# A change to a kernel

A Trainium2 kernel in raw Bass for eight cores. Each change is traced through the code before it is run; then its result is given, and at the end why.

## The inputs

From the reference program:

~~~python
D_MODEL = 1024
BATCH = 8
SEQ = 4096
DEPTH = 2
N_A = DEPTH // 2
N_B = DEPTH - N_A
CONV_WIDTH = 3
N_HEADS = 16
HEAD_DIM = D_MODEL // N_HEADS
D_FF = -(-8 * D_MODEL // (3 * 256)) * 256
Q_BLOCK = 128
N_MOD = 6
LN_EPS = 1e-5
DEEPNORM_ALPHA = (2.0 * DEPTH) ** 0.25
DEEPNORM_BETA = (8.0 * DEPTH) ** -0.25
def setup_inputs(seed: int = 0) -> dict:
    key = jax.random.key(seed)
    ks = jax.random.split(key, 24)
    D, F, H = D_MODEL, D_FF, N_HEADS
    nrm = lambda k, shape, scale: jax.random.normal(k, shape, jnp.float32) * scale
    return {
        "x": nrm(ks[0], (BATCH, SEQ, D), 1.0),
        "c": nrm(ks[1], (BATCH, D), 1.0),
        "w_ada": nrm(ks[2], (DEPTH, D, N_MOD * D), 0.5 * D ** -0.5),
        "b_ada": nrm(ks[3], (DEPTH, N_MOD * D), 0.02),
        "conv_w_in": nrm(ks[4], (N_A, D, 3 * D), D ** -0.5),
        "conv_w": nrm(ks[5], (N_A, CONV_WIDTH, D), CONV_WIDTH ** -0.5),
        "conv_w_out": nrm(ks[6], (N_A, D, D), DEEPNORM_BETA * D ** -0.5),
        "w_ada_kv": nrm(ks[7], (D, 2 * D), 0.5 * D ** -0.5),
        "b_ada_kv": nrm(ks[8], (2 * D,), 0.02),
        "w_k": nrm(ks[9], (D, D), D ** -0.5),
        "w_v": nrm(ks[10], (D, D), DEEPNORM_BETA * D ** -0.5),
        "w_f": nrm(ks[11], (D, H), D ** -0.5),
        "b_f": jax.random.uniform(ks[12], (H,), jnp.float32, 1.0, 5.0),
        "attn_w_q": nrm(ks[13], (N_B, D, D), D ** -0.5),
        "attn_w_o": nrm(ks[14], (N_B, D, D), DEEPNORM_BETA * D ** -0.5),
        "ffn_w_gate": nrm(ks[15], (DEPTH, D, F), D ** -0.5),
        "ffn_w_up": nrm(ks[16], (DEPTH, D, F), D ** -0.5),
        "ffn_w_down": nrm(ks[17], (DEPTH, F, D), DEEPNORM_BETA * F ** -0.5),
        "ln1_g": 1.0 + nrm(ks[18], (DEPTH, D), 0.02),
        "ln1_b": nrm(ks[19], (DEPTH, D), 0.02),
        "ln2_g": 1.0 + nrm(ks[20], (DEPTH, D), 0.02),
        "ln2_b": nrm(ks[21], (DEPTH, D), 0.02),
    }
~~~

## The kernel

This version passes the check below. Parts that the changes do not touch are left out, as marked.

~~~python
import numpy as np
import concourse.bass as bass
import concourse.mybir as mybir
from concourse.bass_utils import run_bass_kernel_spmd
F32 = mybir.dt.float32
BF16 = mybir.dt.bfloat16
AF = mybir.ActivationFunctionType
ALU = mybir.AluOpType
D = 1024
S = 4096
NH = 16
DFF = 2816
NFC = DFF // 128
TT = 512
NT = S // TT
KC = D // 128
# ... lines 17 to 20 left out
def weave(front, back, start, clock):
    for i, _ in enumerate(front):
        clock[0] = i
        if i >= start:
            next(back, None)
# ... lines 26 to 32 left out
def build():
    nc = bass.Bass("TRN2", target_bir_lowering=False)
    pe, act, dve, pool, sp = nc.tensor, nc.scalar, nc.vector, nc.gpsimd, nc.sync
# ... lines 36 to 40 left out
    x = din("x", [S, D])
    cT = din("cT", [128, 8])
    w_ada = din("w_ada", [2, D, 6 * D])
    b_all = din("b_all", [128, 112])
    w_ada_kv = din("w_ada_kv", [D, 2 * D])
    conv_w_in = din("conv_w_in", [D, 3 * D])
    convw = din("convw", [128, 24])
    conv_w_out = din("conv_w_out", [D, D])
    w_k = din("w_k", [D, D])
    w_v = din("w_v", [D, D])
    w_f = din("w_f", [D, NH])
    b_f = din("b_f", [NH, 1])
    w_q = din("w_q", [D, D])
    w_o = din("w_o", [D, D])
    w_gate = din("w_gate", [2, D, DFF])
    w_up = din("w_up", [2, D, DFF])
    w_down = din("w_down", [2, DFF, D])
# ... lines 58 to 60 left out
    out = nc.dram_tensor("out", [S, D], F32, kind="ExternalOutput").ap()
    AXS = [nc.dram_tensor("axs%d" % i, [NT, 128, KC * TT], F32).ap() for i in range(3)]
    HS = [nc.dram_tensor("hs%d" % i, [NT, 128, KC * TT], BF16).ap() for i in range(2)]
    HQd = nc.dram_tensor("hqd", [NT, 128, KC * TT], BF16).ap()
    KSd = nc.dram_tensor("ksd", [NH, 68, S], BF16).ap()
    VSd = nc.dram_tensor("vsd", [NH, 128, S // 128, 128], BF16).ap()
# ... lines 67 to 78 left out
    nbf = A("nbf", [NH, 1], F32)
    epsc = A("epsc", [128, 1], F32)
    onec = A("onec", [128, 1], F32)
    Wf = A("Wf", [128, KC, NH], BF16)
    pv = A("pv", [128, NV * 8], F32)
    carry = A("carry", [128, KC, 2], F32)
    CAR = A("CAR", [NH, 1], F32)
    arena0 = (nc.sbuf_base + 31) // 32 * 32
    def at(name, kb, shape, dt):
        return nc.alloc_sbuf_tensor_at(name, shape, dt, offset=arena0 + int(kb * 1024))
# ... lines 89 to 96 left out
    def flat(t):
        return t[:, :, :].rearrange("p a b -> p (a b)")
# ... lines 99 to 108 left out
    def load_w(key, dst, src):
        i = len(weight_no)
        if i >= 8:
            pool.wait_ge(wt_in[i % 8], 16 * (i // 8))
        pool.dma_start(out=dst, in_=src).then_inc(wt_in[i % 8], 16)
        weight_no[key] = i
# ... lines 115 to 117 left out
    def load_mat(key, dst, src):
        for q in range(4):
            load_w((key, q), dst[:, :, q * 256:(q + 1) * 256],
# ... lines 121 to 127 left out
    def rbank(key):
        return banks[place[key] % 6]
# ... lines 130 to 151 left out
    c_a_out = [sem("c_aout%d" % i) for i in range(3)]
    c_h_out = sem("c_hout")
# ... lines 154 to 165 left out
        sp.dma_start(out=KB0[h % 3][:, :], in_=KSd[h, :, 0:TT]).then_inc(k0_in[h % 3], 16)
        sp.dma_start(out=VB0[h % 3][:, :, :], in_=VSd[h, :, 0:TT // 128, :]).then_inc(v0_in[h % 3], 16)
    Wq = at("Wq", 28, [128, KC, D], BF16)
    Wo = at("Wo", 144, [128, KC, D], BF16)
    def stage_conv():
# ... lines 171 to 174 left out
        XT = at("XT", 92, [128, 4, D], F32)
# ... lines 176 to 181 left out
        AXs = [at("AX%d" % i, (162, 178, 146)[i], [128, KC, TT], F32) for i in range(3)]
# ... lines 183 to 191 left out
        xT = sem("xT")
# ... lines 193 to 239 left out
        def load_x(t):
            if t > 0:
                sp.wait_ge(xT, 8 * t)
            sp.dma_start(out=XT[:, :, :], in_=x[t * TT:(t + 1) * TT, :].rearrange("(s p) d -> p s d", p=128)
                         ).then_inc(x_in, 16)
        def store(t):
            sp.wait_ge(lno, 8 * t + 8)
            sp.dma_start(out=AXS[0][t], in_=flat(AXs[t % 3])).then_inc(c_a_out[t % 3], 16)
            sp.dma_start(out=HS[0][t], in_=flat(H2)).then_inc(c_h_out, 16)
        def sp_prog():
            for o, i in ((ident, ident_in), (lnvt, lnv), (cvw, convw), (cin, cT), (nbf, b_f), (bT, b_all)):
                sp.dma_start(out=o[:, :], in_=i).then_inc(c_in, 16)
            load_x(0)
            for i in range(16):
                load_ada(i)
            load_x(1)
            wait_w(sp, ("Win", 3, 0))
            for i in range(16, 28):
                load_ada(i)
            load_x(2)
            for i in range(28, NADA):
                load_ada(i)
            for t in range(2, NT):
                store(t - 2)
                if t + 1 < NT:
                    load_x(t + 1)
        def pool_prog():
            pool.dma_start(out=maskb[:, :], in_=mask_in[:, 0:128]).then_inc(m_in, 16)
            pool.dma_start(out=Wf[:, :, :], in_=w_f.rearrange("(kc p) n -> p kc n", p=128)).then_inc(wf_in, 16)
            pool.wait_ge(ada_acc, 11)
            for mm in range(4):
                for part in PARTS:
                    load_w(("Win", mm, part), Win[:, mm, part, :, :],
                           conv_w_in[:, part * D + mm * 256:part * D + (mm + 1) * 256].rearrange(
                               "(kc p) n -> p kc n", p=128))
            for mm in range(4):
                load_w(("Wout", mm), Wout[:, mm, :, :],
                       conv_w_out[:, mm * 256:(mm + 1) * 256].rearrange("(kc p) n -> p kc n", p=128))
            pool.wait_ge(ada_ev, 6)
            for n in range(7):
                load_gate_up(0, n)
# ... lines 281 to 296 stand in the diff
                pe.wait_ge(x_in, 16 * (t + 1))
            pe_wait_bank(("cx", t, ch))
            for s_ in range(4):
                ins = pe.transpose(rbank(("cx", t, ch))[:, s_ * 128:(s_ + 1) * 128],
                                   XT[:, s_, ch * 128:(ch + 1) * 128], ident[:, :])
            ins.then_inc(xT, 1)
        def pe_ada(v):
            pe.wait_ge(ada_acc, 8 * v + 8)
            if v > 0:
                pe.wait_ge(ada_ev, v)
            if v == 5:
                pe.wait_ge(lnr, 1)
            for j in range(8):
                ins = pe.matmul(banks[7][:, v * 8 + j:v * 8 + j + 1], acc[v % 2][:, j * 128:(j + 1) * 128], onec[:, :],
                                start=True, stop=True)
            ins.then_inc(ada_sum, 1)
        def pe_mean(t):
            pe.wait_ge(rb_r, 8 * t + 8)
            if t > 0:
                pe.wait_ge(cen, 8 * t)
            for m in range(KC):
                ins = pe.matmul(banks[6][:, :], onesb[:, :], RB[:, m, :], start=(m == 0), stop=(m == KC - 1))
            ins.then_inc(mean_s, 1)
        def pe_var(t):
            pe.wait_ge(sq_s, 8 * t + 8)
            if t > 0:
                pe.wait_ge(lnr, 2 * t)
            if t < 2:
                pe.wait_ge(ada_ev, 5 + t)
            for m in range(KC):
                ins = pe.matmul(banks[7][:, :], onesb[:, :], RB[:, m, :], start=(m == 0), stop=(m == KC - 1))
            ins.then_inc(var_s, 1)
        def pe_prog():
# ... lines 330 to 335 left out
            for t in range(NT):
                pe.wait_ge(h_s, 8 * t + 8)
                for m in range(KC):
                    for part in PARTS:
# ... lines 340 to 343 left out
                        for kc in range(KC):
                            ins = pe.matmul(rbank(key)[:, :], Win[:, m // 2, part, kc, (m % 2) * 128:(m % 2) * 128 + 128],
# ... lines 346 to 356 left out
                for m in range(KC):
# ... lines 358 to 362 left out
                    for kc in range(KC):
                        ins = pe.matmul(rbank(("co", t, m))[:, :], Wout[:, m // 2, kc, (m % 2) * 128:(m % 2) * 128 + 128],
# ... lines 365 to 377 left out
        def act_transposed(t, ch):
            ax = AXs[t % 3]
            if ch == 0 and t >= 3:
                act.wait_ge(c_a_out[t % 3], 16 * (t // 3))
            act.wait_ge(xT, 8 * t + ch + 1)
            key = ("cx", t, ch)
            if t > 0:
                act.activation(out=H[:, ch, :], in_=rbank(key)[:, :], func=AF.Identity,
                               scale=pvec(0)[:, ch:ch + 1], bias=mvec(0, 0)[:, ch:ch + 1]).then_inc(h_s, 1)
            act.activation(out=ax[:, ch, :], in_=rbank(key)[:, :], func=AF.Copy, scale=ALPHA).then_inc(xT_used, 1)
        def act_rstd(t):
# ... lines 389 to 391 left out
            act.activation(out=RS[:, :], in_=banks[7][:, :], func=AF.Ln, scale=1.0 / D,
# ... lines 393 to 395 left out
        def act_square(t, m):
            act.wait_ge(cen, 8 * t + m + 1)
            act.activation(out=RB[:, m, :], in_=AXs[t % 3][:, m, :], func=AF.Square).then_inc(sq_s, 1)
        def act_affine(t, m):
            ax = AXs[t % 3]
            hA, hB, aG, aB = pvec(3), pvec(4), pvec(1), pvec(2)
            act.wait_ge(nrm, 8 * t + m + 1)
            if m == 0 and t > 0:
                act.wait_ge(c_h_out, 16 * t)
# ... lines 405 to 408 left out
        def act_prog():
# ... lines 410 to 414 left out
            for t in range(NT):
                for m in range(KC):
# ... lines 417 to 420 left out
                    act.activation(out=VSb[n % 2][:, :], in_=rbank(("ci", t, m, 2))[:, :],
# ... lines 422 to 434 left out
                for m in range(KC):
                    act.wait_ge(y_used, 8 * t + m + 1)
                    act.activation(out=RB[:, m, :], in_=AXs[t % 3][:, m, :], func=AF.Copy).then_inc(rb_r, 1)
# ... lines 438 to 469 left out
        def dve_chain(t, m):
# ... lines 471 to 475 left out
            dve.tensor_tensor(out=u[:, 2:TT + 2], in0=rbank(("ci", t, m, 1))[:, :], in1=VSb[n % 2][:, :],
# ... lines 477 to 491 left out
            dve.tensor_tensor(out=Z[:, m, :], in0=rbank(("ci", t, m, 0))[:, :], in1=cv[:, :],
                              op=ALU.mult).then_inc(z_done, 1)
        def dve_center(t, m):
            ax = AXs[t % 3]
            if m == 0:
                dve.wait_ge(mean_s, t + 1)
            dve.scalar_tensor_tensor(out=ax[:, m, :], in0=banks[6][:, :], scalar=-1.0 / D, in1=ax[:, m, :],
                                     op0=ALU.mult, op1=ALU.add).then_inc(cen, 1)
        def dve_norm(t, m):
            ax = AXs[t % 3]
# ... lines 502 to 504 left out
        def dve_prog():
# ... lines 506 to 526 left out
            for ch in range(KC):
                dve.wait_ge(xT_used, ch + 1)
                dve.tensor_scalar(out=H[:, ch, :], in0=AXs[0][:, ch, :], scalar1=pvec(15)[:, ch:ch + 1],
                                  scalar2=mvec(0, 0)[:, ch:ch + 1], op0=ALU.mult, op1=ALU.add).then_inc(h_s, 1)
            dve.wait_ge(ini_s, 4)
            for t in range(NT):
# ... lines 533 to 552 left out
                    dve.wait_ge(ada_ev, 5)
                    pv_second_norm(0)
                    dve.wait_ge(pv_s, npv[0])
                if t == 2:
                    dve_ada_out(5)
                for m in range(KC):
                    dve.wait_ge(yc, 8 * t + m + 1)
                    dve.scalar_tensor_tensor(out=AXs[t % 3][:, m, :], in0=rbank(("co", t, m))[:, :],
                                             scalar=g1[:, m:m + 1], in1=AXs[t % 3][:, m, :],
                                             op0=ALU.mult, op1=ALU.add).then_inc(y_used, 1)
                    if t > 0 and m > 0:
                        dve_norm(t - 1, m - 1)
                        if m == KC - 1:
                            dve_norm(t - 1, m)
        def dve_tail():
            yield
            for m in range(0, KC, 2):
                dve_center(NT - 1, m)
                dve_center(NT - 1, m + 1)
                yield
            for _ in range(3):
                yield
            for m in range(0, KC, 2):
                dve_norm(NT - 1, m)
                dve_norm(NT - 1, m + 1)
                yield
        def sp_next():
            sp.wait_ge(bcv, 24 * NT)
            sp.wait_ge(xT, 8 * NT)
            sp.wait_ge(c_h_out, 16)
# ... lines 583 to 588 stand in the diff
            sp.wait_ge(c_h_out, 16 * NT)
            yield
        pool_prog()
        sp_prog()
        pe_prog()
        act_prog()
# ... lines 595 to 607 stand in the diff
        if name not in ffn_sems:
            ffn_sems[name] = sem("f_" + name)
        return ffn_sems[name]
    def stage_ffn(l, ax_in, h_in, ax_dst, gvec, aG, aB, final, before):
# ... lines 612 to 618 stand in the diff
        RS = at(q + "RS", (194, 200)[l], [128, TT], F32)
        SQ = at(q + "SQ", (196, 202)[l], [128, TT], F32)
        OS = [at(q + "OS%d" % i, 192 + 2 * i, [128, 512], F32) for i in range(2)] if final else []
        OL = [at("OL%d" % i, 2 * i, [128, 512], F32) for i in range(8)] if final else []
        def o_buf(t, n):
            return OL[n] if t == NT - 1 else OS[n % 2]
        macc = [at("macc%d" % i, 190 + 2 * i, [128, 512], F32) for i in range(2)] if not final else []
        mring = [at("mring%d" % i, 198 + 2 * i, [128, 512], F32) for i in range(3)] if not final else []
        h_ld = [fsem("h_ld%d" % i) for i in range(2)]
        a_ld = fsem("a_ld")
        gate_s = fsem("gate")
        up_s = fsem("up")
        sl_s = fsem("silu")
        g_s = fsem("g")
        yc = fsem("yc")
        y_used = fsem("y_used")
        acc_s = fsem("acc")
        sq_s = fsem("sq")
        mean_s = fsem("mean")
        cen = fsem("cen")
        var_s = fsem("var")
        lnr = fsem("lnr")
        nrm = fsem("nrm")
        lno = fsem("lno")
        a_out = fsem("aout")
        oT = fsem("oT")
        os_act = fsem("os_act")
        os_dve = fsem("os_dve")
        o_out = [fsem("oout%d" % i) for i in range(2)]
        ring_in = [fsem("ring_in%d" % i) for i in range(3)]
# ... lines 649 to 651 left out
        NPIECE = 0 if final else 128
# ... lines 653 to 662 left out
        def half_at(t, f):
            s = NFC * (t - 1) + f - 9
            return s // 8 if t >= 1 and s >= 0 and s % 8 == 0 and s < NPIECE else -1
        while final and len(rot) % 6:
            take(("none",))
        freed["none"] = lambda: None
        for t in range(NT):
            for f in range(NFC):
# ... lines 671 to 674 left out
                if final and t > 0 and f >= 19:
                    take(("fo", t - 1, 2 * (f - 19)))
                    take(("fo", t - 1, 2 * (f - 19) + 1))
            if final and t > 0:
                take(("fo", t - 1, 6))
                take(("fo", t - 1, 7))
            for m in range(KC):
                take(("fd", l, t, m))
        if final:
# ... lines 684 to 690 left out
        freed["fg"] = lambda l_, t, f: pe.wait_ge(sl_s, NFC * (NT * l_ + t) + f + 1)
        freed["fu"] = lambda l_, t, f: pe.wait_ge(g_s, NFC * (NT * l_ + t) + f + 1)
        freed["fd"] = lambda l_, t, m: pe.wait_ge(y_used, KC * (NT * l_ + t) + m + 1)
        if not final:
            freed["fa"] = lambda h: pe.wait_ge(half_ev, h + 1)
        else:
            freed["fo"] = free_fo
        def pe_front(t):
            h = Hs[t % 2]
            pe.wait_ge(h_ld[t % 2], 16 * ((T0 + t) // 2 + 1))
            for f in range(NFC):
                for k in range(2):
                    key = (("fg", "fu")[k], l, t, f)
                    if t == 0 and f % 2 == 0:
                        wait_w(pe, ("gu", l, f + k))
                    if t == 0 and final and f == 2 and k == 0:
                        pe.wait_ge(ot_s, NT * NH)
                    pe_wait_bank(key)
                    for kc in range(KC):
                        ins = pe.matmul(rbank(key)[:, :], W1[l][:, f // 2 * 2 + k, kc, (f % 2) * 128:(f % 2) * 128 + 128],
                                        h[:, kc, :], start=(kc == 0), stop=(kc == KC - 1))
                    ins.then_inc((gate_s, up_s)[k], 1)
                hf = half_at(t, f)
                if hf >= 0:
                    pe_wait_bank(("fa", hf))
                    pe.wait_ge(ring_acc, 8 * hf + 8)
                    for j in range(4):
                        ins = pe.matmul(rbank(("fa", hf))[:, j:j + 1], macc[hf % 2][:, j * 128:(j + 1) * 128], onec[:, :],
                                        start=True, stop=True)
                    ins.then_inc(half_sum, 1)
                yield
        def pe_down(t):
            for m in range(KC):
                pe_wait_bank(("fd", l, t, m))
                for f in range(NFC):
                    if m == 0 and f in (0, NFC - 2, NFC - 1):
# ... lines 727 to 733 stand in the diff
            h = Hs[t % 2]
            yield
            pe.wait_ge(acc_s, A0[t] + 10)
            if t > 0:
                pe.wait_ge(cen, 8 * (T0 + t))
            pe.matmul(banks[6][:, :], onesb[:, :], h[:, 0, :], start=True, stop=False)
            pe.matmul(banks[6][:, :], onesb[:, :], h[:, 1, :], start=False, stop=True).then_inc(mean_s, 1)
            yield
            for _ in range(KC + 1):
                yield
            if t > 0:
                pe.wait_ge(lnr, 2 * (T0 + t))
            if t < NT - 1:
                pe.wait_ge(acc_s, A0[t] + 28)
                pe.matmul(banks[7][:, :], onesb[:, :], h[:, 2, :], start=True, stop=False)
                pe.matmul(banks[7][:, :], onesb[:, :], h[:, 3, :], start=False, stop=True).then_inc(var_s, 1)
            else:
                for m in range(KC):
                    pe.wait_ge(sq_s, KC * l + m + 1)
                    ins = pe.matmul(banks[7][:, :], onesb[:, :], h[:, m, :], start=(m == 0), stop=(m == KC - 1))
                ins.then_inc(var_s, 1)
            yield
            for _ in range(6):
                yield
            if final:
                for n in range(8):
                    s_, half = n // 2, n % 2
                    if n < 2:
                        pe.wait_ge(lno, 8 * (T0 + t) + 4 + 4 * half)
                    pe_wait_bank(("fo", t, n))
                    for k in range(4):
                        ins = pe.transpose(rbank(("fo", t, n))[:, k * 128:(k + 1) * 128],
                                           AX[:, half * 4 + k, s_ * 128:(s_ + 1) * 128], ident[:, :])
# ... lines 767 to 769 left out
        def act_front(t):
            for f in range(NFC):
                n = NFC * (T0 + t) + f
# ... lines 773 to 775 left out
                act.activation(out=SL[n % 2][:, :], in_=rbank(("fg", l, t, f))[:, :], func=AF.Silu).then_inc(sl_s, 1)
                yield
        def act_back(t):
            yield
            yield
            for m in range(KC):
                if t == NT - 1:
                    act.wait_ge(cen, 8 * (T0 + t) + m + 1)
                    act.activation(out=Hs[t % 2][:, m, :], in_=AX[:, m, :], func=AF.Square).then_inc(sq_s, 1)
# ... lines 785 to 789 left out
            act.activation(out=RS[:, :], in_=banks[7][:, :], func=AF.Ln, scale=1.0 / D,
# ... lines 791 to 795 left out
            for m in range(KC):
                act.wait_ge(nrm, 8 * (T0 + t) + m + 1)
                act.activation(out=AX[:, m, :], in_=AX[:, m, :], func=AF.Identity,
# ... lines 799 to 803 left out
            if final:
                for n in range(0, 8, 2):
# ... lines 806 to 809 left out
                    act.activation(out=o_buf(t, n)[:, :], in_=rbank(("fo", t, n))[:, :], func=AF.Copy).then_inc(os_act, 1)
# ... lines 811 to 824 left out
        def dve_front(t):
            for f in range(NFC):
                n = NFC * (T0 + t) + f
                if final and t == 0 and f == 8:
# ... lines 829 to 833 left out
                dve.tensor_tensor(out=Gt[:, f, :], in0=rbank(("fu", l, t, f))[:, :], in1=SL[n % 2][:, :],
                                  op=ALU.mult).then_inc(g_s, 1)
                if t >= 1 and NFC * (t - 1) + f < NPIECE:
                    dve_piece(NFC * (t - 1) + f)
                hf = half_at(t, f)
                if hf >= 0:
                    c0 = half_cols(hf)
                    dve.wait_ge(half_sum, hf + 1)
                    dve.tensor_tensor(out=modT[:, c0:c0 + 4], in0=rbank(("fa", hf))[:, 0:4], in1=bT[:, c0:c0 + 4],
                                      op=ALU.add).then_inc(half_ev, 1)
                if not final and t == NT - 1 and f == 0:
# ... lines 845 to 857 left out
        def dve_down(t):
            a0 = A0[t]
            dve.wait_ge(a_ld, 16 * (T0 + t + 1))
            for m in range(KC):
                dve.wait_ge(yc, 8 * (T0 + t) + m + 1)
                dve.scalar_tensor_tensor(out=AX[:, m, :], in0=rbank(("fd", l, t, m))[:, :], scalar=gvec[:, m:m + 1],
                                         in1=AX[:, m, :], op0=ALU.mult, op1=ALU.add).then_inc(y_used, 1)
                if m > 0:
# ... lines 866 to 868 left out
                    dve.tensor_tensor(out=RS[:, :], in0=AX[:, 0, :] if m == 1 else RS[:, :], in1=AX[:, m, :],
                                      op=ALU.add).then_inc(acc_s, 1)
            dve_two_terms(RS, Hs[t % 2], 0, a0 + 7)
        def dve_back(t):
# ... lines 873 to 876 left out
            for m in range(KC):
                dve.scalar_tensor_tensor(out=AX[:, m, :], in0=banks[6][:, :], scalar=-1.0 / D, in1=AX[:, m, :],
# ... lines 879 to 885 left out
                dve.tensor_tensor(out=RS[:, :] if m == 0 else SQ[:, :], in0=AX[:, m, :], in1=AX[:, m, :],
# ... lines 887 to 896 left out
            for m in range(KC):
                dve.tensor_tensor(out=AX[:, m, :], in0=AX[:, m, :], in1=RS[:, :], op=ALU.mult).then_inc(nrm, 1)
# ... lines 899 to 902 left out
            if final:
                for n in range(1, 8, 2):
                    i = 8 * t + n
                    dve.wait_ge(oT, i + 1)
                    if i >= 2 and t < NT - 1:
                        dve.wait_ge(o_out[1], 16 * (i // 2))
                    dve.tensor_copy(out=o_buf(t, n)[:, :], in_=rbank(("fo", t, n))[:, :]).then_inc(os_dve, 1)
                    yield
        def load_h(t):
            if t >= 2:
                sp.wait_ge(var_s, T0 + t - 1)
            sp.dma_start(out=flat(Hs[t % 2]), in_=h_in[t]).then_inc(h_ld[t % 2], 16)
        def store(t):
            sp.wait_ge(lno, 8 * (T0 + t) + 8)
            sp.dma_start(out=ax_dst[t], in_=flat(AX)).then_inc(a_out, 16)
        def pool_prog():
            if not final:
                for p in range(NPIECE):
                    if p >= 3:
                        pool.wait_ge(ring_acc, p - 2)
                    pool.dma_start(out=mring[p % 3][:, :], in_=half_src(p)).then_inc(ring_in[p % 3], 16)
            else:
                for t in range(NT):
                    for n in range(8):
                        s_, half = n // 2, n % 2
                        r0 = t * TT + s_ * 128
                        pool.wait_ge((os_act, os_dve)[half], 4 * t + n // 2 + 1)
                        pool.dma_start(out=out[r0:r0 + 128, half * 512:(half + 1) * 512],
                                       in_=o_buf(t, n)[:, :]).then_inc(o_out[half], 16)
                pool.wait_ge(o_out[0], 16 * 4 * NT)
                pool.wait_ge(o_out[1], 16 * 4 * NT)
        def sp_prog():
# ... lines 935 to 946 stand in the diff
                if not final:
                    store(t - 1)
                    sp.wait_ge(a_out, 16 * t)
                else:
                    sp.wait_ge(oT, 8 * t)
                sp.dma_start(out=flat(AX), in_=ax_in[t]).then_inc(a_ld, 16)
        pool_prog()
        sp_prog()
        for t in range(NT):
            weave(pe_front(t), pe_back(t - 1) if t > 0 else before[0](), 1, now)
            pe_down(t)
        for t in range(NT):
            weave(act_front(t), act_back(t - 1) if t > 0 else before[1](), 1, now)
        for t in range(NT):
            weave(dve_front(t), dve_back(t - 1) if t > 0 else before[2](), 1, now)
            dve_down(t)
        if final:
            for back in (pe_back, act_back, dve_back):
                for _ in back(NT - 1):
                    pass
            return None
        def sp_next():
            sp.wait_ge(up_s, NFC * NT)
            sp.wait_ge(a_out, 16 * 2)
            yield
            sp.wait_ge(yc, KC * NT)
            yield
            store(NT - 1)
            sp.wait_ge(a_out, 16 * NT)
            yield
        return (lambda: pe_back(NT - 1)), (lambda: act_back(NT - 1)), (lambda: dve_back(NT - 1)), sp_next, up_s, yc
# ... lines 978 to 992 stand in the diff
        hk_act = sem("hk_act")
        hk_dve = sem("hk_dve")
        hq_act = sem("hq_act")
        hq_dve = sem("hq_dve")
        hq_out = [sem("hq_out%d" % i) for i in range(2)]
        f_s = sem("k_f")
        lf_s = sem("k_lf")
        nf_s = sem("k_nf")
        fb_s = sem("k_fb")
        fb_out = sem("k_fbout")
        k_s = sem("k_k")
        kev_act = sem("k_kev_act")
        kev_dve = sem("k_kev_dve")
        k_out = [sem("k_kout%d" % i) for i in range(2)]
        v_s = sem("k_v")
        vev_act = sem("k_vev_act")
        vev_dve = sem("k_vev_dve")
        v_out = [sem("k_vout%d" % i) for i in range(3)]
        one_s = sem("k_one")
        init_s = sem("k_init")
        kvA, kvB = pvec(14), kvvec(0)
        qA, qB = pvec(13), mvec(1, 0)
        KS4 = KSd[:, 0:64, :].rearrange("(pr a) d t -> a d pr t", a=2)
        VS4 = VSd.rearrange("h p j c -> p h j c")
        for c in range(NT):
            take(("kf", c))
            for pr in range(KC):
                take(("kk", c, pr))
            for n in range(8):
                take(("kv", c, n))
# ... lines 1023 to 1031 left out
        def pe_tile(c):
            HKV = HKVs[c % 2]
# ... lines 1034 to 1038 left out
            for kc in range(KC):
                ins = pe.matmul(rbank(("kf", c))[0:NH, :], Wf[:, kc, :], HKV[:, kc, :], start=(kc == 0), stop=(kc == KC - 1))
            ins.then_inc(f_s, 1)
            yield
            for pr in range(KC):
                if c == 0 and pr % 2 == 0:
                    wait_w(pe, ("Wk", pr // 2))
                pe_wait_bank(("kk", c, pr))
                for kc in range(KC):
                    ins = pe.matmul(rbank(("kk", c, pr))[:, :], Wk[:, kc, pr * 128:(pr + 1) * 128], HKV[:, kc, :],
                                    start=(kc == 0), stop=(kc == KC - 1))
                ins.then_inc(k_s, 1)
                yield
            if c == 0:
                for q in range(4):
                    wait_w(pe, ("Wv", q))
            for n in range(8):
                s_, half = n // 2, n % 2
                pe_wait_bank(("kv", c, n))
                for kc in range(KC):
                    ins = pe.matmul(rbank(("kv", c, n))[:, :], HKV[:, kc, s_ * 128:(s_ + 1) * 128],
                                    Wv[:, kc, half * 512:(half + 1) * 512], start=(kc == 0), stop=(kc == KC - 1))
                ins.then_inc(v_s, 1)
                yield
        def act_hkv(c):
            AX, HKV = AXs[c % 2], HKVs[c % 2]
            act.wait_ge(a_ld[c % 2], 16 * (c // 2 + 1))
            if c >= 2:
                act.wait_ge(v_s, 8 * (c - 1))
            for ch in range(0, KC, 1 if c == 0 else 2):
                act.activation(out=HKV[:, ch, :], in_=AX[:, ch, :], func=AF.Identity,
                               scale=kvA[:, ch:ch + 1], bias=kvB[:, ch:ch + 1]).then_inc(hk_act, 1)
        def act_hq(c):
            if c >= 2:
                act.wait_ge(hq_out[c % 2], 16 * (c // 2))
            for ch in range(0, KC, 2):
# ... lines 1075 to 1082 stand in the diff
            act.activation(out=LF[:, :], in_=rbank(("kf", c))[0:NH, :], func=AF.Exp, scale=-1.0,
                           bias=nbf[:, 0:1]).then_inc(lf_s, 1)
            act.wait_ge(lf_s, 2 * c + 1)
            act.activation(out=LF[:, :], in_=LF[:, :], func=AF.Ln, bias=1.0).then_inc(lf_s, 1)
            act_hq(c)
            yield
            if c >= 2:
                act.wait_ge(k_out[c % 2], 32 * (c // 2))
            for pr in range(0, KC, 2):
                act.wait_ge(k_s, 8 * c + pr + 1)
                act.activation(out=KTs[c % 2][:, pr, :], in_=rbank(("kk", c, pr))[:, :],
# ... lines 1094 to 1099 stand in the diff
                if v < 3:
                    act.wait_ge(one_s, 3)
                else:
                    act.wait_ge(v_out[v % 3], 16 * (v // 3))
                act.activation(out=VST[v % 3][:, 0:8, 0:64],
                               in_=rbank(("kv", c, n))[:, :].rearrange("p (h d) -> p h d", d=64),
                               func=AF.Copy).then_inc(vev_act, 1)
                yield
                yield
        def dve_hkv(c):
            AX, HKV = AXs[c % 2], HKVs[c % 2]
            dve.wait_ge(a_ld[c % 2], 16 * (c // 2 + 1))
            if c >= 2:
                dve.wait_ge(v_s, 8 * (c - 1))
            for ch in range(1, KC, 2):
                dve.tensor_scalar(out=HKV[:, ch, :], in0=AX[:, ch, :], scalar1=kvA[:, ch:ch + 1],
                                  scalar2=kvB[:, ch:ch + 1], op0=ALU.mult, op1=ALU.add).then_inc(hk_dve, 1)
        def dve_hq(c):
            dve.wait_ge(a_ld[c % 2], 16 * (c // 2 + 1))
            if c == 0:
                dve.wait_ge(f_s, 1)
            if c >= 2:
                dve.wait_ge(hq_out[c % 2], 16 * (c // 2))
            for ch in range(1, KC, 2):
                dve.tensor_scalar(out=HQs[c % 2][:, ch, :], in0=AXs[c % 2][:, ch, :], scalar1=qA[:, ch:ch + 1],
                                  scalar2=qB[:, ch:ch + 1], op0=ALU.mult, op1=ALU.add).then_inc(hq_dve, 1)
        def dve_gate(c):
            dve.wait_ge(lf_s, 2 * c + 2)
            dve.wait_ge(init_s, 3 + c)
            if c > 0:
                dve.wait_ge(fb_s, 5 * c)
            dve.tensor_tensor_scan(out=NF[:, :], data0=ONE16[:, :], data1=LF[:, :], initial=CAR[:, 0:1],
                                   op0=ALU.mult, op1=ALU.add).then_inc(nf_s, 1)
            dve.wait_ge(nf_s, c + 1)
            dve.tensor_copy(out=CAR[:, 0:1], in_=NF[:, TT - 1:TT]).then_inc(init_s, 1)
            if c > 0:
                dve.wait_ge(fb_out, 16 * c)
            dve.tensor_copy(out=FB4[:, 1, :], in_=NF[:, :]).then_inc(fb_s, 1)
            dve.wait_ge(fb_s, 5 * c + 1)
            dve.tensor_tensor(out=NR[:, :], in0=NF[:, :], in1=FB4[:, 1, :], op=ALU.subtract).then_inc(fb_s, 1)
            dve.wait_ge(fb_s, 5 * c + 2)
            dve.tensor_copy(out=FB4[:, 2, :], in_=NR[:, :]).then_inc(fb_s, 1)
            dve.wait_ge(fb_s, 5 * c + 3)
            dve.tensor_tensor(out=NR[:, :], in0=NR[:, :], in1=FB4[:, 2, :], op=ALU.subtract).then_inc(fb_s, 1)
            dve.wait_ge(fb_s, 5 * c + 4)
            dve.tensor_copy(out=FB4[:, 3, :], in_=NR[:, :]).then_inc(fb_s, 1)
        def dve_tile(c):
            if c == 0:
# ... lines 1148 to 1155 stand in the diff
            if c >= 2:
                dve.wait_ge(k_out[c % 2], 32 * (c // 2))
            for pr in range(1, KC, 2):
                yield
# ... lines 1160 to 1165 stand in the diff
                v = 4 * c + n // 2
                dve.wait_ge(v_s, 8 * c + n + 1)
                if v < 3:
                    dve.wait_ge(one_s, 3)
                else:
                    dve.wait_ge(v_out[v % 3], 16 * (v // 3))
                dve.tensor_copy(out=VST[v % 3][:, 8:16, 0:64],
                                in_=rbank(("kv", c, n))[:, :].rearrange("p (h d) -> p h d", d=64)).then_inc(vev_dve, 1)
        def pool_prog():
            pool.wait_ge(up_done, NFC * NT)
            load_mat("Wk", Wk, w_k)
            load_mat("Wv", Wv, w_v)
            load_mat("Wq", Wq, w_q)
            pool.wait_ge(down_done, KC * NT)
            for i in range(3):
                pool.memset(VST[i][:, :, 64:128], 1.0).then_inc(one_s, 1)
            load_mat("Wo", Wo, w_o)
            for c in range(NT):
                pool.wait_ge(hq_act, 4 * c + 4)
                pool.wait_ge(hq_dve, 4 * c + 4)
                pool.dma_start(out=HQd[c], in_=flat(HQs[c % 2])).then_inc(hq_out[c % 2], 16)
                pool.wait_ge(fb_s, 5 * c + 5)
                pool.dma_start(out=KSd[:, 64:68, c * TT:(c + 1) * TT], in_=FB4[:, :, :]).then_inc(fb_out, 16)
            for q in range(4):
                wait_w(pool, ("Wq", q))
                wait_w(pool, ("Wo", q))
            pool.wait_ge(fb_out, 16 * NT)
            for i in range(2):
                pool.wait_ge(hq_out[i], 16 * (NT // 2))
        def sp_prog():
            ends = before[3]()
            for c in range(2):
                next(ends)
                sp.dma_start(out=flat(AXs[c]), in_=AXS[1][c]).then_inc(a_ld[c], 16)
            for c in range(NT):
                if c == 2:
                    next(ends)
# ... lines 1203 to 1213 left out
                if c + 2 < NT:
# ... lines 1215 to 1218 left out
                    sp.dma_start(out=flat(AXs[c % 2]), in_=AXS[1][c + 2]).then_inc(a_ld[c % 2], 16)
# ... lines 1220 to 1239 left out
        act_hkv(0)
# ... lines 1241 to 1243 left out
    def stage_attn(v_done, v_stored, f_stored, k_stored, hq_stored, hk_act, hk_dve, vev_act, vev_dve):
        ax_stored = fsem("aout")
        AX = at("AXa", 160, [128, KC, TT], F32)
        HQs = [at("HQ%d" % i, 16 * i, [128, KC, TT], BF16) for i in range(2)]
        QTs = [at("QT%d" % i, (92, 116)[i], [68, NH, TT], BF16) for i in range(2)]
# ... lines 1249 to 1257 left out
        a_ld = sem("a_ald")
# ... lines 1259 to 1283 left out
        for c in range(NT):
            base.append(base[-1] + NH * NG[c])
# ... lines 1286 to 1306 left out
        def at_slot(c, s):
            return base[c] + 1 + s * (NH * NG[c] - 4) // 144
        def at_q(c, k):
            if c == 0:
                return 1 + k * (NH * NG[0] - 4) // 64
            return at_slot(c, k if k < 32 else 72 + k if k < 48 else 80 + k)
        def at_y(c, k):
            if c + 1 == NT:
                return 1 + k // 8 if k < 64 else 9 if k < 72 else 16
            if c + 2 == NT:
                return base[c + 1] + 8 + k * (NH * NG[c + 1] - 80) // 80 + (24 if k >= 72 else 0)
# ... lines 1318 to 1354 left out
        def pe_front(c):
            pe.wait_ge(hq_ld[c % 2], 16 * (c // 2 + 1))
            HQ = HQs[c % 2]
# ... lines 1358 to 1392 left out
        def pe_score(c, h, k, i):
            g = NH * c + h
            if k == 0:
                if c == 0:
                    pe.wait_ge(k0_in[h % 3], 16 * (h // 3 + 1))
                else:
                    pe.wait_ge(k_in[(g - NH) % 3], 16 * ((g - NH) // 3 + 1))
# ... lines 1400 to 1407 left out
            kb = KB[(g - NH) % 3] if c else KB0[h % 3]
# ... lines 1409 to 1414 left out
        def pe_value(c, h, k, i):
            g = NH * c + h
            if k == 0:
                if c == 0:
                    pe.wait_ge(v0_in[h % 3], 16 * (h // 3 + 1))
                else:
                    pe.wait_ge(v_in[(g - NH) % 3], 16 * ((g - NH) // 3 + 1))
# ... lines 1422 to 1424 left out
            o, vb = banks[4 + g % 2], VB[(g - NH) % 3] if c else VB0[h % 3]
# ... lines 1426 to 1439 left out
        def pe_prog():
# ... lines 1441 to 1444 left out
            for i in range(base[NT] + TURN):
# ... lines 1446 to 1452 left out
                next(bg)
            flush(bg)
        def beside(back, front):
            going = []
            while now[0] < base[NT] + TURN or going:
# ... lines 1458 to 1461 left out
                going = [g for g in going if next(g, 1) is None]
# ... lines 1463 to 1478 left out
        def act_back(c):
# ... lines 1480 to 1483 left out
            act.activation(out=RS[:, :], in_=sbank(("var", c, 0))[:, :], func=AF.Ln, scale=1.0 / D,
# ... lines 1485 to 1489 left out
        def act_prog():
            bg = beside(act_back, act_front)
            for i in range(base[NT]):
                now[0] = i
                act_exp(*locate(i), i)
                next(bg)
            flush(bg)
        def dve_head(c, h, i):
            g = NH * c + h
# ... lines 1499 to 1524 left out
        def dve_back(c):
            for m in range(KC):
                yield from until(at_y(c, 8 * m + 7))
                if m == 0:
                    dve.wait_ge(a_ld, 16 * c + 16)
# ... lines 1530 to 1532 left out
                dve.scalar_tensor_tensor(out=AX[:, m, :], in0=sbank(("y", c, m))[:, :], scalar=g1[:, m:m + 1],
                                         in1=AX[:, m, :], op0=ALU.mult, op1=ALU.add).then_inc(y_used, 1)
                dve.wait_ge(y_used, 8 * c + m + 1)
                dve.tensor_copy(out=H4[:, m, :], in_=AX[:, m, :]).then_inc(rb_r, 1)
            for m in range(KC):
                yield from until(at_y(c, 71) + 2 + (m * STEP[c + 1] if c + 1 < NT else m // 2))
                if m == 0:
                    dve.wait_ge(mean_s, c + 1)
                    dve.tensor_scalar(out=MN[:, :], in0=sbank(("mean", c, 0))[:, :], scalar1=-1.0 / D, scalar2=None,
                                      op0=ALU.mult).then_inc(mn_s, 1)
                    dve.wait_ge(mn_s, c + 1)
                dve.tensor_tensor(out=AX[:, m, :], in0=AX[:, m, :], in1=MN[:, :], op=ALU.add).then_inc(cen, 1)
                dve.wait_ge(cen, 16 * c + 2 * m + 1)
                dve.tensor_tensor(out=H4[:, m, :], in0=AX[:, m, :], in1=AX[:, m, :], op=ALU.mult).then_inc(cen, 1)
            hA, hB, aG, aB = pvec(8), pvec(9), pvec(6), pvec(7)
            for m in range(KC):
# ... lines 1549 to 1552 left out
                dve.tensor_tensor(out=AX[:, m, :], in0=AX[:, m, :], in1=RS[:, :], op=ALU.mult).then_inc(nrm, 1)
                dve.wait_ge(nrm, n + 1)
                dve.tensor_scalar(out=H4[:, m, :], in0=AX[:, m, :], scalar1=hA[:, m:m + 1], scalar2=hB[:, m:m + 1],
# ... lines 1556 to 1558 left out
                dve.tensor_scalar(out=AX[:, m, :], in0=AX[:, m, :], scalar1=aG[:, m:m + 1], scalar2=aB[:, m:m + 1],
                                  op0=ALU.mult, op1=ALU.add).then_inc(lno, 1)
        def dve_prog():
# ... lines 1562 to 1564 left out
            for i in range(base[NT] + TURN):
# ... lines 1566 to 1570 left out
                next(bg)
            flush(bg)
        def sp_prog():
# ... lines 1574 to 1576 left out
            for g in (*range(3, 6), *range(NH, NH + 3), *range(6, NH), *range(NH + 3, NT * NH)):
                c, h = g // NH, g % NH
                b = g - 3
                if not NH <= g < NH + 3:
                    sp.wait_ge(pv_s, base[b // NH] + (b % NH + 1) * NG[b // NH])
# ... lines 1582 to 1585 left out
                sp.dma_start(out=KB[(g - NH) % 3][:, 0:n], in_=KSd[h, :, 0:n]).then_inc(k_in[(g - NH) % 3], 16)
                sp.dma_start(out=VB[(g - NH) % 3][:, 0:n // 128, :], in_=VSd[h, :, 0:n // 128, :]).then_inc(v_in[(g - NH) % 3], 16)
        def load_hq(c):
            if c > 1:
                pool.wait_ge(q_s, 8 * (c - 1))
            pool.dma_start(out=flat(HQs[c % 2]), in_=HQd[c]).then_inc(hq_ld[c % 2], 16)
# ... lines 1592 to 1598 left out
        def store(c):
            pool.wait_ge(lno, 8 * c + 8)
            pool.dma_start(out=AXS[2][c], in_=flat(AX)).then_inc(a_out, 16)
            pool.dma_start(out=HS[1][c], in_=flat(H4)).then_inc(h_out, 16)
        def pool_prog():
# ... lines 1604 to 1610 left out
            pool.dma_start(out=flat(AX), in_=AXS[1][0]).then_inc(a_ld, 16)
# ... lines 1612 to 1614 left out
            for c in range(NT):
# ... lines 1616 to 1619 left out
                if c == NT - 1:
# ... lines 1621 to 1624 left out
                    for n in range(4):
                        load_down(1, n)
                if c > 0:
                    store(c - 1)
                    pool.wait_ge(a_out, 16 * c)
                    pool.dma_start(out=flat(AX), in_=AXS[1][c]).then_inc(a_ld, 16)
# ... lines 1631 to 1633 left out
            for n in range(4, 11):
                load_down(1, n)
# ... lines 1636 to 1651 left out
    ends = stage_conv()
    ends = stage_ffn(0, AXS[0], HS[0], AXS[1], mvec(0, 5), pvec(11), pvec(12), False, ends)
    ends = stage_attn(*stage_kv(ends))
    stage_ffn(1, AXS[2], HS[1], None, mvec(1, 5), lvec(2, 1), lvec(3, 1), True, ends)
# ... lines 1656 to 1663 left out
def kernel(x, c, w_ada, b_ada, conv_w_in, conv_w, conv_w_out, w_ada_kv, b_ada_kv,
# ... lines 1665 to 1676 left out
    shared = {
        "w_ada": f(w_ada), "b_all": f(b_all), "w_ada_kv": f(w_ada_kv),
        "conv_w_in": f(conv_w_in)[0], "convw": f(convw), "conv_w_out": f(conv_w_out)[0],
        "w_k": f(w_k), "w_v": f(w_v), "w_f": f(w_f), "b_f": f(b_f).reshape(NH, 1),
# ... lines 1681 to 1692 left out
    return np.stack([np.asarray(r["out"], dtype=np.float32).reshape(S, D) for r in res.results], axis=0)
~~~

## The check

Each version is built for the chip and then run in the instruction-level simulator with its race detector on. The run must end, and the outputs must be finite and agree with the reference within bounds. A version can fail by a data race, a semaphore race, a deadlock, NaN or inf, wrong values, a read of memory that it has not written, or a refusal by the build. The simulator fills memory that was never written with NaN and refuses most reads of bytes that still belong to an earlier tile.

## Change 1, to the kernel above

~~~diff
--- before.py
+++ after.py
@@ -281,16 +281,16 @@
             pool.wait_ge(c_a_out[2], 16 * 2)
             for n in range(4):
                 load_down(0, n)
+            pool.wait_ge(xT, 8 * NT)
+            for n in range(4, 8):
+                load_down(0, n)
             pool.wait_ge(bcv, 24 * NT)
             for n in range(7, 22):
                 if n == 19:
                     pool.wait_ge(yc, 8 * NT)
                 load_gate_up(0, n)
-            for n in range(4, 11):
-                if n == 4:
-                    pool.wait_ge(c_a_out[0], 16 * 3)
-                if n == 8:
-                    pool.wait_ge(c_a_out[1], 16 * 3)
+            pool.wait_ge(c_a_out[1], 16 * 3)
+            for n in range(8, 11):
                 load_down(0, n)
         def pe_transposes(t, ch):
             if ch == 0:
@@ -583,6 +583,9 @@
             sp.wait_ge(c_a_out[0], 16)
             yield
             store(NT - 2)
+            sp.wait_ge(c_a_out[0], 16 * 3)
+            sp.wait_ge(c_h_out, 16 * 2)
+            yield
             store(NT - 1)
             for i, n in enumerate((3, 3, 2)):
                 sp.wait_ge(c_a_out[i], 16 * n)
@@ -595,13 +598,14 @@
         dve_prog()
         return pe_tail, act_tail, dve_tail, sp_next
     W1 = [at("f%d_W1" % l, 0, [128, 22, KC, 256], BF16) for l in range(2)]
-    Wd = [at("f%d_Wd" % l, (146, 92)[l], [128, NFC, D], BF16) for l in range(2)]
+    Wd = [[at("f%d_Wd%d" % (l, i), ((146, 92, 178), (92, 108, 124))[l][i], [128, (8, 8, 6)[i], D], BF16) for i in range(3)]
+          for l in range(2)]
     def load_gate_up(l, n):
         src = (w_gate, w_up)[n % 2][l]
         load_w(("gu", l, n), W1[l][:, n, :, :],
                src[:, (n // 2) * 256:(n // 2) * 256 + 256].rearrange("(kc p) n -> p kc n", p=128))
     def load_down(l, n):
-        load_w(("dn", l, n), Wd[l][:, 2 * n:2 * n + 2, :],
+        load_w(("dn", l, n), Wd[l][n // 4][:, 2 * n % 8:2 * n % 8 + 2, :],
                w_down[l][n * 256:(n + 1) * 256, :].rearrange("(f p) n -> p f n", p=128))
     ffn_sems = {}
     def fsem(name):
@@ -612,7 +616,7 @@
         T0 = NT * l
         A0 = [28 * t + l * (28 * NT - 18) for t in range(NT)]
         q = "f%d_" % l
-        AX = at(q + "AX", (92, 160)[l], [128, KC, TT], F32)
+        AX = at(q + "AX", (162, 160)[l], [128, KC, TT], F32)
         Hs = [at(q + "H%d" % i, ((108, 116), (184, 176))[l][i], [128, KC, TT], BF16) for i in range(2)]
         Gt = at(q + "G", (124, 136)[l], [128, NFC, TT], BF16)
         SL = [at(q + "SL%d" % i, 88 + 2 * i, [128, TT], F32) for i in range(2)]
@@ -727,7 +731,7 @@
                         pe.wait_ge(g_s, NFC * (T0 + t) + (f + 1 if f else NFC - 2))
                     if t == 0 and m == 0 and f % 2 == 0:
                         wait_w(pe, ("dn", l, f // 2))
-                    ins = pe.matmul(rbank(("fd", l, t, m))[:, :], Wd[l][:, f, m * 128:(m + 1) * 128], Gt[:, f, :],
+                    ins = pe.matmul(rbank(("fd", l, t, m))[:, :], Wd[l][f // 8][:, f % 8, m * 128:(m + 1) * 128], Gt[:, f, :],
                                     start=(f == 0), stop=(f == NFC - 1))
                 ins.then_inc(yc, 1)
         def pe_back(t):
@@ -935,12 +939,11 @@
             ends = before[3]()
             next(ends)
             load_h(0)
+            next(ends)
+            sp.dma_start(out=flat(AX), in_=ax_in[0]).then_inc(a_ld, 16)
+            load_h(1)
             if not final:
-                sp.dma_start(out=flat(AX), in_=ax_in[0]).then_inc(a_ld, 16)
-            next(ends)
-            load_h(1)
-            if final:
-                sp.dma_start(out=flat(AX), in_=ax_in[0]).then_inc(a_ld, 16)
+                next(ends)
             for t in range(1, NT):
                 if t + 1 < NT:
                     load_h(t + 1)
@@ -978,15 +981,15 @@
     def stage_kv(before):
         Wk = at("Wk", 44, [128, KC, D], BF16)
         Wv = at("Wv", 60, [128, KC, D], BF16)
-        AXs = [at("AXk%d" % i, (0, 160)[i], [128, KC, TT], F32) for i in range(2)]
+        AXs = [at("AXk%d" % i, (0, 92)[i], [128, KC, TT], F32) for i in range(2)]
         HKVs = [at("HKV%d" % i, (16, 76)[i], [128, KC, TT], BF16) for i in range(2)]
-        HQs = [at("HQk%d" % i, (176, 108)[i], [128, KC, TT], BF16) for i in range(2)]
+        HQs = [at("HQk%d" % i, (184, 108)[i], [128, KC, TT], BF16) for i in range(2)]
         KTs = [at("KT%d" % i, (84, 136)[i], [128, KC, TT], BF16) for i in range(2)]
         VST = [at("VST%d" % i, 124 + 4 * i, [128, NH, 128], BF16) for i in range(3)]
         LF = at("LF", 198, [NH, TT], F32)
         NF = at("NF", 200, [NH, TT], F32)
         NR = at("NR", 202, [NH, TT], F32)
-        ONE16 = at("ONE16", 184, [NH, TT], F32)
+        ONE16 = at("ONE16", 192, [NH, TT], F32)
         FB4 = at("FB4", 24, [NH, 4, TT], BF16)
         up_done, down_done = before[4], before[5]
         a_ld = [sem("k_ald%d" % i) for i in range(2)]
@@ -1075,8 +1078,6 @@
                 act.activation(out=HQs[c % 2][:, ch, :], in_=AXs[c % 2][:, ch, :], func=AF.Identity,
                                scale=qA[:, ch:ch + 1], bias=qB[:, ch:ch + 1]).then_inc(hq_act, 1)
         def act_tile(c):
-            if c + 1 < NT:
-                act_hkv(c + 1)
             act.wait_ge(f_s, c + 1)
             if c > 0:
                 act.wait_ge(nf_s, c)
@@ -1094,6 +1095,8 @@
                                func=AF.Copy).then_inc(kev_act, 1)
                 yield
                 yield
+            if c + 1 < NT:
+                act_hkv(c + 1)
             for n in range(0, 8, 2):
                 v = 4 * c + n // 2
                 act.wait_ge(v_s, 8 * c + n + 1)
@@ -1148,8 +1151,6 @@
                 dve.memset(ONE16[:, :], 1.0).then_inc(init_s, 1)
                 dve.memset(CAR[:, :], 0.0).then_inc(init_s, 1)
                 dve.memset(FB4[:, 0, :], -1.0).then_inc(init_s, 1)
-            if c + 1 < NT:
-                dve_hkv(c + 1)
             dve_hq(c)
             yield
             dve_gate(c)
@@ -1160,6 +1161,8 @@
                 yield
                 dve.wait_ge(k_s, 8 * c + pr + 1)
                 dve.tensor_copy(out=KTs[c % 2][:, pr, :], in_=rbank(("kk", c, pr))[:, :]).then_inc(kev_dve, 1)
+            if c + 1 < NT:
+                dve_hkv(c + 1)
             for n in range(1, 8, 2):
                 yield
                 yield
~~~

### Trace

1. The hunks, in order.
 - Conv `pool_prog`: pieces 4..7 of `load_down(0, n)` move up behind `xT`, 8 * NT. The wait on `c_a_out[0]` goes. Pieces 8..10 keep `c_a_out[1]`.
 - Conv `sp_next`: waits `c_a_out[0]` 48 and `c_h_out` 32 and a yield go in between `store(6)` and `store(7)`.
 - `Wd` becomes three tiles per layer; `load_down` and `pe_down` index them.
 - `AX` of FFN 0 moves from 92 to 162 KB.
 - FFN `sp_prog`: `load_h(0)`, next, AX load, `load_h(1)`, then a third next when not final.
 - KV: `AXk1` 160 to 92, `HQk0` 176 to 184, `ONE16` 184 to 192.
 - `act_hkv(c+1)` and `dve_hkv(c+1)` move behind the K evacuations.

2. Indices of `Wd`. `Wd[l][n // 4][:, 2 * n % 8:2 * n % 8 + 2]`: n=0 gives tile 0 rows 0:2; n=5 tile 1 rows 2:4; n=10 tile 2 rows 4:6 of 6. The reader takes `[f // 8][f % 8]`: f=21 is tile 2 row 5. They agree. A row is 2 KB, so tiles take 16, 16 and 12 KB. Layer 1 sits at 92..108, 108..124, 124..136, the addresses of the old 44 KB block.

3. Layer 0: tile 0 at 146..162 is conv's `AXs[2]` (tiles 2 and 5), behind `c_a_out[2]` 32. Tile 2 at 178..190 is `AXs[1]` (tiles 1, 4, 7), behind `c_a_out[1]` 48. Tile 1 at 92..108 is exactly `XT` (4 * 1024 * 4 bytes = 16 KB), behind `xT` 64, which the last transposes of tile 7 increment on completion. Does anything else of conv live in 92..108? The printed lines place only XT there.

4. Does the new Pool order hang? `c_a_out[2]` 32 needs `store(5)`, in conv's SP loop at t=7; `xT` 64 needs `load_x(7)`, issued at t=6. Neither needs weights that Pool has not loaded. Slot counts in `load_w` follow issue order, so the reorder only renumbers keys.

5. FFN 0's `AX` at 162..178 is conv's `AXs[0]`, last used by tile 6. SP runs `store(6)` (after `lno` 56), then waits `c_a_out[0]` 48, the third store from that buffer, and only then loads AX. The tail's work on tile 7 is in `AXs[1]`. This load is ordered. Next calls: three yields, three nexts; the final path still takes two.

6. `load_h(1)` writes `Hs[1]`, 116..124 KB. Formerly it followed `store(7)`, all the `c_a_out` waits and `sp.wait_ge(c_h_out, 16 * NT)`. Now it follows `store(6)`, `c_a_out[0]` 48 and `c_h_out` 32, with `store(7)` issued later. The source is covered: `HS[0][1]` has landed, since `act_affine` waits `c_h_out` 16 * t before each tile, so stores go one at a time. What of the destination?

7. Which conv buffers are live then? Tile 7's tail still uses `RB` (8 KB), `H2` (8 KB) and `RS`. `store(6)` is still reading `H2`, as `c_h_out` 32 only proves tiles 0 and 1, and `act_affine(7, m)` writes `H2` afterwards. The lines that place H2 and RB (176 to 191) are left out, so the place has to come from printed constraints.
 - 0..28 takes `load_gate_up(0, 0..6)` after `ada_ev` 6, early in conv. 28..76 is overwritten after `bcv`, 76..88 after `yc`, neither of which covers H2.
 - 92..108 is XT; 146..194 holds the three AXs. 108..116 is written by `load_h(0)` after `bcv` 192 and before `store(6)`, so H2 cannot be there.
 - 124..146 is `Gt`, which `dve_front(0)` fills while the tail runs; no printed DVE wait covers H2's store.
 - From 194 up lie FFN 0's RS, SQ and `mring`. `mring` is loaded by Pool after `c_a_out[1]` 48, and RS written by DVE in `dve_down(0)`; neither printed path waits on `c_h_out` 128.
 What remains is 116..124, exactly 8 KB, whose first overwriter was `load_h(1)`, and the removed order was the printed one that put an overwriter after `c_h_out` 128.

8. So with H2 (or RB of tile 7, equally live) at 116..124, the new order lets an SP DMA write there while ACT is still to write tile 7. No printed wait closes this: `c_h_out` 112 and 128 both come after, in the third next.

9. KV moves. `AXk1` at 92..108 loads after `sp.wait_ge(yc, KC * NT)`, so `Wd[0][1]` has been read. `HQk0` at 184..192 covers the end of Wd tile 2 and macc0. `dve_hq(0)` waits `f_s` 1, and ACT does too in `act_tile(0)`; the `kf` matmuls follow every down matmul and every macc read on PE, where matmuls complete in program order. `ONE16` at 192 covers macc1: the last half (s=120, t=6, f=19) was awaited by DVE through `half_sum` 16.

10. `hkv` moves. `act_hkv(c+1)` waits `a_ld` and, from c+1=2, `v_s` 8c, which protects the HKV of tile c-1. At c=0 it needs AXk1, loaded at SP's second next. `act_hq(c)` still follows `act_hkv(c)` with its `a_ld` wait, while `dve_hq` has its own. PE needs HKV(c+1) only in the next tile. For c=6 the last `hkv(7)` is issued, for c=7 none. No circle appears.

11. Attention's `QTs[0]` at 92 now covers AXk1. KV's Pool waits for every `hq_act`, `hq_dve` and `hq_out` before `load_hq(0)` in its program order, and PE's Q matmuls wait on that load, so the reads of AXk1 are over. KB0 and VB0 have no printed address; no verdict rests on them.

12. Weighing: the Wd, AX and KV moves each have a closing wait. The early `load_h(1)` lost the only printed wait that protected conv's tail buffer in 116..124. The address is inferred rather than read, which leaves some doubt. The forecast is a data race on that buffer between the load of `Hs[1]` and the store or the tail's writes, met before any wrong value is compared.

Verdict before the run: it fails with a data race (chance of passing: 27 in 100).

### Result

The version failed with a data race.

~~~text
RaceCondition: Single-core race (core 0)
WRITE(H2_70) without proper synchronization with prior op WRITE(f0_H1_5335) that updates f_h_ld1 to 16, but this WRITE only waited on f_h_ld1 >= 0. The prior op is SDMA packets on HWDGE queue of SP (qSPDynamicHW) engines 0,1,2,3,4,5,6,7,8,9,10,11,12,13,14,15 (#78 on engine 0).
Prior Instruction I-5610 :  SP DMACopy out=[dt.bfloat16@f0_H1_5335_set:[[4096, 128], [1, 4096]]] in=[dt.bfloat16@hs0_set+524288:[[4096, 128], [1, 4096]]] queue=qSPDynamicHW mode=Copy oob_is_err=True cce_op=AluOpType.bypass single_packet=False ant_dge_precooked=True  update:S[f_h_ld1]+=16
Current Instruction I-10615 : ACT Activation out=[dt.bfloat16@H2_70_set:[[4096, 128], [1, 512]]] in=[dt.float32@AX1_79_set:[[4096, 128], [1, 512]], dt.float32@pv_set+32:[[128, 128], [1, 1]], dt.float32@pv_set+24:[[128, 128], [1, 1]], 0] func=ActivationFunctionType.Identity 
~~~

## Trying a fix

Steps 6 to 8 found it: I-5610, `load_h(1)` from `hs0_set+524288`, writes `f0_H1_5335` over `H2_70`, which I-10615 still writes without having waited for `f_h_ld1` 16. The repair must restore `c_h_out` 128 before `load_h(1)`, while leaving the early AX load in place.

~~~diff
--- before.py
+++ after.py
@@ -942,7 +942,7 @@
             next(ends)
             sp.dma_start(out=flat(AX), in_=ax_in[0]).then_inc(a_ld, 16)
-            load_h(1)
             if not final:
                 next(ends)
+            load_h(1)
             for t in range(1, NT):
                 if t + 1 < NT:
~~~

`load_h(1)` now follows the third next, whose `c_h_out` 128 proves that every store of `H2`, and so every ACT write to it, is over. The final layer keeps its order. `store(7)` needs no `Hs[1]` data, so no circle is visible, and tile 0 of the FFN uses only `Hs[0]`. Left-out waits of attention around the moved `AXk1`, `HQk0` and `ONE16` could still hide a second race, but the traced orders for those moves hold. Chance of passing: 85 in 100.

The patched version passed the check.

The pass confirms that loading `Hs[1]` behind the third `next(ends)` removes the race; the check finds no second fault. It gives up only the early `load_h(1)`; the early AX load stays. The third next also waits for the `c_a_out` totals, which `H2` does not need, but this is the order before the change. Neither the moves nor the other hunks were tested alone, and the patched version was not run on a chip.

## Why change 1 failed

The rule is the code's: reused bytes need a wait that covers their last use by another engine. Before the change, `load_h(1)` followed the `next(ends)` that ended in `sp.wait_ge(c_h_out, 16 * NT)`, after tile 7's last write and store. The race is real on a chip: engines are ordered only by semaphores, so the tail can overwrite FFN tile 1's input, or the load can overwrite `H2` before it is stored.

The trace in hindsight. Steps 6 to 8 decided it. One sentence of step 8 is false: the wait on `c_h_out` 112 is ACT's, in `act_affine(7, 0)`, and of that semaphore the third next on SP waits only for 128. The placing of `H2` at 116..124 in step 7 was inferred by elimination, since its line is left out; it skipped 88..92, which is too small for 8 KB. The message settles that `H2` overlaps `Hs[1]`, though it prints no address. That the tail writes `H2` in `act_affine` also rested on left-out lines, and the message fits it. The load against `store(6)`'s read is not named by the message; the patched version puts `c_h_out` 128 between them. Step 11's `load_hq(0)` order rests on left-out lines, and the patched version passes with that part unchanged.

To carry over. When a load into reused SBUF is moved earlier across a generator's yields, check which wait on the old tenant's last store it no longer follows, and whether the old stage's tail still writes those bytes.
